# Attention output projection: evacuation shared between the Scalar and Vector engines, weight splits issued earlier, and PE work reordered around it

A Trainium2 kernel in raw Bass, reviewed for correctness before it was run.

## The reference

~~~python
import math
import jax, jax.numpy as jnp
from jax import lax
import numpy as np
D_MODEL = 1024
BATCH = 1
SEQ = 256
DEPTH = 2
N_MIXERS = 2
N_META = 16
D_FF = 2816
CONV_WIDTH = 3
HEAD_DIM = 64
V_DIM = 2 * HEAD_DIM
N_HEADS = D_MODEL // (2 * HEAD_DIM)
ROT_DIM = HEAD_DIM // 4
ROPE_THETA = 500000.0
Q_BLOCK = 128
FRONT_PAD = Q_BLOCK - N_META
N_CONV_LAYERS = (DEPTH + N_MIXERS - 1) // N_MIXERS
N_ATTN_LAYERS = DEPTH // N_MIXERS
NORM_EPS = 1e-6
SUBLN_EPS = 1e-5
NEG_INF = -1e30
def rms_norm(t, g, eps=NORM_EPS):
    t32 = t.astype(jnp.float32)
    t32 = t32 * lax.rsqrt(jnp.mean(t32 * t32, axis=-1, keepdims=True) + eps)
    return t32.astype(t.dtype) * g.astype(t.dtype)
def swiglu(h, w_gu, w_down):
    g, u = jnp.split(h @ w_gu, 2, axis=-1)
    return (jax.nn.silu(g) * u) @ w_down
def short_conv_mixer(h, w_in, conv_w, w_out):
    b, c, xt = jnp.split(h @ w_in, 3, axis=-1)
    u = c * xt
    u = lax.conv_general_dilated(
        u, conv_w[:, None, :].astype(u.dtype),
        window_strides=(1,), padding=((CONV_WIDTH - 1, 0),),
        dimension_numbers=('NWC', 'WIO', 'NWC'),
        feature_group_count=u.shape[-1])
    return (b * u) @ w_out
def partial_rope(t, cos, sin):
    half = ROT_DIM // 2
    t1 = t[..., :half]
    t2 = t[..., half:ROT_DIM]
    c = cos[None, :, None, None, :]
    s = sin[None, :, None, None, :]
    return jnp.concatenate([t1 * c - t2 * s, t1 * s + t2 * c, t[..., ROT_DIM:]], axis=-1)
def diff_attention_mixer(h, w_qkv, lam_p, subln_g, w_o, lambda_init):
    bsz, seq_len, d = h.shape
    dt = h.dtype
    q, k, v = jnp.split(h @ w_qkv, 3, axis=-1)
    q = q.reshape(bsz, seq_len, N_HEADS, 2, HEAD_DIM)
    k = k.reshape(bsz, seq_len, N_HEADS, 2, HEAD_DIM)
    v = v.reshape(bsz, seq_len, N_HEADS, V_DIM)
    pos = jnp.arange(seq_len, dtype=jnp.float32)
    inv_freq = ROPE_THETA ** (-jnp.arange(0, ROT_DIM, 2, dtype=jnp.float32) / ROT_DIM)
    ang = pos[:, None] * inv_freq[None, :]
    cos = jnp.cos(ang).astype(dt)
    sin = jnp.sin(ang).astype(dt)
    q = partial_rope(q, cos, sin)
    k = partial_rope(k, cos, sin)
    q = jnp.pad(q, ((0, 0), (FRONT_PAD, 0), (0, 0), (0, 0), (0, 0))).transpose(0, 2, 3, 1, 4)
    k = jnp.pad(k, ((0, 0), (FRONT_PAD, 0), (0, 0), (0, 0), (0, 0))).transpose(0, 2, 3, 1, 4)
    v = jnp.pad(v, ((0, 0), (FRONT_PAD, 0), (0, 0), (0, 0))).transpose(0, 2, 1, 3)
    lp = seq_len + FRONT_PAD
    lam32 = lam_p.astype(jnp.float32)
    lam = (jnp.exp(jnp.sum(lam32[0] * lam32[1])) - jnp.exp(jnp.sum(lam32[2] * lam32[3]))
           + lambda_init)
    scale = HEAD_DIM ** -0.5
    outs = []
    for j in range(lp // Q_BLOCK):
        q0, q1 = j * Q_BLOCK, (j + 1) * Q_BLOCK
        qb = q[:, :, :, q0:q1]
        kb = k[:, :, :, :q1]
        vb = v[:, :, :q1]
        s = jnp.einsum('bhcqd,bhckd->bhcqk', qb, kb).astype(jnp.float32) * scale
        qi = jnp.arange(q0, q1)[:, None]
        ki = jnp.arange(q1)[None, :]
        mask = (ki <= qi) & (ki >= FRONT_PAD)
        p = jax.nn.softmax(jnp.where(mask, s, NEG_INF), axis=-1)
        a = p[:, :, 0] - lam * p[:, :, 1]
        outs.append(jnp.einsum('bhqk,bhkv->bhqv', a.astype(dt), vb))
    o = jnp.concatenate(outs, axis=2)[:, :, FRONT_PAD:]
    o = rms_norm(o, subln_g, SUBLN_EPS) * (1.0 - lambda_init)
    o = o.transpose(0, 2, 1, 3).reshape(bsz, seq_len, d)
    return o @ w_o
def first_inputs(seed: int = 0) -> dict:
    key = jax.random.key(seed)
    ks = jax.random.split(key, 20)
    def nrm(k, shape, scale):
        return jax.random.normal(k, shape, jnp.float32) * scale
    def gains(k, shape):
        return 1.0 + nrm(k, shape, 0.02)
    D = D_MODEL
    return {
        'x': nrm(ks[0], (BATCH, SEQ, D), 1.0),
        'meta_tokens': nrm(ks[1], (N_META, D), 1.0),
        'ln_ffn1': gains(ks[2], (DEPTH, 2, D)),
        'ffn1_w_gu': nrm(ks[3], (DEPTH, D, 2 * D_FF), D ** -0.5),
        'ffn1_w_down': nrm(ks[4], (DEPTH, D_FF, D), D_FF ** -0.5),
        'ln_mix': gains(ks[5], (DEPTH, 2, D)),
        'conv_w_in': nrm(ks[6], (N_CONV_LAYERS, D, 3 * D), D ** -0.5),
        'conv_w': nrm(ks[7], (N_CONV_LAYERS, CONV_WIDTH, D), CONV_WIDTH ** -0.5),
        'conv_w_out': nrm(ks[8], (N_CONV_LAYERS, D, D), D ** -0.5),
        'attn_w_qkv': nrm(ks[9], (N_ATTN_LAYERS, D, 3 * D), D ** -0.5),
        'attn_lambda': nrm(ks[10], (N_ATTN_LAYERS, 4, HEAD_DIM), 0.1),
        'attn_subln_g': gains(ks[11], (N_ATTN_LAYERS, V_DIM)),
        'attn_w_o': nrm(ks[12], (N_ATTN_LAYERS, D, D), D ** -0.5),
        'ln_ffn2': gains(ks[13], (DEPTH, 2, D)),
        'ffn2_w_gu': nrm(ks[14], (DEPTH, D, 2 * D_FF), D ** -0.5),
        'ffn2_w_down': nrm(ks[15], (DEPTH, D_FF, D), D_FF ** -0.5),
    }
def first_block(x, meta_tokens, ln_ffn1, ffn1_w_gu, ffn1_w_down, ln_mix,
              conv_w_in, conv_w, conv_w_out, attn_w_qkv, attn_lambda,
              attn_subln_g, attn_w_o, ln_ffn2, ffn2_w_gu, ffn2_w_down):
    bsz = x.shape[0]
    meta = jnp.broadcast_to(meta_tokens.astype(x.dtype)[None], (bsz, N_META, x.shape[-1]))
    h = jnp.concatenate([meta, x], axis=1)
    for i in range(DEPTH):
        f = swiglu(rms_norm(h, ln_ffn1[i, 0]), ffn1_w_gu[i], ffn1_w_down[i])
        h = h + 0.5 * rms_norm(f, ln_ffn1[i, 1])
        hn = rms_norm(h, ln_mix[i, 0])
        j = i // N_MIXERS
        if i % N_MIXERS == 0:
            m = short_conv_mixer(hn, conv_w_in[j], conv_w[j], conv_w_out[j])
        else:
            lambda_init = 0.8 - 0.6 * math.exp(-0.3 * i)
            m = diff_attention_mixer(hn, attn_w_qkv[j], attn_lambda[j],
                                     attn_subln_g[j], attn_w_o[j], lambda_init)
        h = h + rms_norm(m, ln_mix[i, 1])
        f = swiglu(rms_norm(h, ln_ffn2[i, 0]), ffn2_w_gu[i], ffn2_w_down[i])
        h = h + 0.5 * rms_norm(f, ln_ffn2[i, 1])
    return h[:, N_META:]
HGRN_HEADS = 4
HGRN_KEY = 128
HGRN_VAL = 128
HGRN_KW = HGRN_HEADS * HGRN_KEY
HGRN_VW = HGRN_HEADS * HGRN_VAL
HGRN_CHUNK = 64
POOL_WINDOWS = (2, 4, 8, 16)
POOL_GROUP = 128
POOL_WIDTH = POOL_GROUP * len(POOL_WINDOWS)
FOX_HEADS = 16
FOX_HEAD_DIM = 64
FOX_WIDTH = FOX_HEADS * FOX_HEAD_DIM
FOX_BLOCK = 128
EVEN_IN = 2 * HGRN_KW + 2 * HGRN_VW + 2 * POOL_WIDTH
EVEN_MIX = HGRN_VW + POOL_WIDTH
ODD_IN = 4 * FOX_WIDTH + FOX_HEADS
N_EVEN = (DEPTH + 1) // 2
N_ODD = DEPTH // 2
EPS = 1e-6
def rms_norm_2(x, g):
    xf = x.astype(jnp.float32)
    y = xf * lax.rsqrt(jnp.mean(xf * xf, axis=-1, keepdims=True) + EPS)
    return (y * g.astype(jnp.float32)).astype(x.dtype)
def hgrn2_chunked(q, k, v, logf):
    b_, s_, h_, kd = q.shape
    vd = v.shape[-1]
    nc = s_ // HGRN_CHUNK
    def to_chunks(t):
        return t.reshape(b_, nc, HGRN_CHUNK, h_, t.shape[-1]).transpose(1, 0, 3, 2, 4)
    causal = jnp.tril(jnp.ones((HGRN_CHUNK, HGRN_CHUNK), dtype=bool))
    def step(state, inp):
        qc, kc, vc, gc = inp
        cum = jnp.cumsum(gc, axis=2)
        diff = cum[:, :, :, None, :] - cum[:, :, None, :, :]
        decay = jnp.where(causal[:, :, None], jnp.exp(jnp.minimum(diff, 0.0)), 0.0)
        scores = jnp.einsum('bhtk,bhsk,bhtsk->bhts', qc, kc, decay)
        out = (jnp.einsum('bhts,bhsv->bhtv', scores, vc)
               + jnp.einsum('bhtk,bhkv->bhtv', qc * jnp.exp(cum), state))
        last = cum[:, :, -1:, :]
        state = (jnp.exp(last[:, :, 0, :])[..., None] * state
                 + jnp.einsum('bhsk,bhsv->bhkv', kc * jnp.exp(last - cum), vc))
        return state, out
    s0 = jnp.zeros((b_, h_, kd, vd), jnp.float32)
    _, out = lax.scan(step, s0, (to_chunks(q), to_chunks(k), to_chunks(v), to_chunks(logf)))
    return out.transpose(1, 0, 3, 2, 4).reshape(b_, s_, h_, vd)
def multiscale_pool(u):
    b_, s_, _ = u.shape
    groups = u.reshape(b_, s_, len(POOL_WINDOWS), POOL_GROUP)
    csum = jnp.cumsum(groups, axis=1)
    csum = jnp.concatenate([jnp.zeros_like(csum[:, :1]), csum], axis=1)
    pos = jnp.arange(s_)
    outs = []
    for gi, w in enumerate(POOL_WINDOWS):
        cg = csum[:, :, gi]
        lagged = jnp.concatenate([jnp.zeros((b_, w - 1, POOL_GROUP), cg.dtype), cg[:, :s_ - w + 1]], axis=1)
        count = jnp.minimum(pos + 1, w).astype(cg.dtype)[None, :, None]
        outs.append((cg[:, 1:] - lagged) / count - groups[:, :, gi])
    return jnp.stack(outs, axis=2)
def even_mixer(h, w_in, lower, onorm_g, pool_w, pool_scale, w_out):
    b_, s_, _ = h.shape
    proj = (h @ w_in).astype(jnp.float32)
    cuts = [HGRN_KW, 2 * HGRN_KW, 2 * HGRN_KW + HGRN_VW, 2 * HGRN_KW + 2 * HGRN_VW,
            2 * HGRN_KW + 2 * HGRN_VW + POOL_WIDTH]
    q, f, i, g_a, u, g_b = jnp.split(proj, cuts, axis=-1)
    lb = lower.astype(jnp.float32)
    forget = lb + (1.0 - lb) * jax.nn.sigmoid(f)
    logf = jnp.log(forget)
    key = 1.0 - forget
    kh = lambda t: t.reshape(b_, s_, HGRN_HEADS, HGRN_KEY)
    o_a = hgrn2_chunked(kh(q), kh(key), i.reshape(b_, s_, HGRN_HEADS, HGRN_VAL), kh(logf))
    o_a = rms_norm_2(o_a, onorm_g.reshape(HGRN_HEADS, HGRN_VAL)).reshape(b_, s_, HGRN_VW) * jax.nn.silu(g_a)
    pooled = multiscale_pool(u)
    o_b = jnp.einsum('bsgc,gcd->bsgd', pooled, pool_w.astype(jnp.float32)).reshape(b_, s_, POOL_WIDTH)
    o_b = o_b * pool_scale.astype(jnp.float32) * jax.nn.silu(g_b)
    mixed = jnp.concatenate([o_a, o_b], axis=-1).astype(h.dtype)
    return mixed @ w_out
def odd_mixer(h, w_in, b_f, qnorm_g, knorm_g, w_out):
    b_, s_, _ = h.shape
    proj = (h @ w_in).astype(jnp.float32)
    q, k, v, g, fl = jnp.split(proj, [FOX_WIDTH, 2 * FOX_WIDTH, 3 * FOX_WIDTH, 4 * FOX_WIDTH], axis=-1)
    hd = lambda t: t.reshape(b_, s_, FOX_HEADS, FOX_HEAD_DIM)
    q = rms_norm_2(hd(q), qnorm_g).transpose(0, 2, 1, 3)
    k = rms_norm_2(hd(k), knorm_g).transpose(0, 2, 1, 3)
    v = hd(v).transpose(0, 2, 1, 3)
    logf = jax.nn.log_sigmoid(fl + b_f.astype(jnp.float32))
    cumf = jnp.cumsum(logf, axis=1).transpose(0, 2, 1)
    scale = FOX_HEAD_DIM ** -0.5
    outs = []
    for blk in range(s_ // FOX_BLOCK):
        q0 = blk * FOX_BLOCK
        q1 = q0 + FOX_BLOCK
        logits = (jnp.einsum('bhqd,bhkd->bhqk', q[:, :, q0:q1], k[:, :, :q1]) * scale
                  + cumf[:, :, q0:q1, None] - cumf[:, :, None, :q1])
        mask = jnp.arange(q0, q1)[:, None] >= jnp.arange(q1)[None, :]
        probs = jax.nn.softmax(jnp.where(mask, logits, -jnp.inf), axis=-1)
        outs.append(jnp.einsum('bhqk,bhkd->bhqd', probs, v[:, :, :q1]))
    o = jnp.concatenate(outs, axis=2).transpose(0, 2, 1, 3).reshape(b_, s_, FOX_WIDTH)
    o = o * jax.nn.silu(g)
    return o.astype(h.dtype) @ w_out
def second_inputs(seed: int = 0) -> dict:
    key = jax.random.key(seed)
    ks = jax.random.split(key, 16)
    nrm = jax.random.normal
    f32 = jnp.float32
    return {
        'x': nrm(ks[0], (BATCH, SEQ, D_MODEL), f32),
        'c': nrm(ks[1], (BATCH, D_MODEL), f32),
        'norm_g': 1.0 + 0.05 * nrm(ks[2], (DEPTH, D_MODEL), f32),
        'ada_w': 0.5 * D_MODEL ** -0.5 * nrm(ks[3], (DEPTH, D_MODEL, 3 * D_MODEL), f32),
        'ada_b': 0.02 * nrm(ks[4], (DEPTH, 3 * D_MODEL), f32),
        'hgrn_lb': 0.1 * nrm(ks[5], (DEPTH + 1, HGRN_KW), f32),
        'even_w_in': D_MODEL ** -0.5 * nrm(ks[6], (N_EVEN, D_MODEL, EVEN_IN), f32),
        'hgrn_onorm_g': 1.0 + 0.05 * nrm(ks[7], (N_EVEN, HGRN_VW), f32),
        'pool_w': POOL_GROUP ** -0.5 * nrm(ks[8], (N_EVEN, len(POOL_WINDOWS), POOL_GROUP, POOL_GROUP), f32),
        'pool_scale': 1.0 + 0.05 * nrm(ks[9], (N_EVEN, POOL_WIDTH), f32),
        'even_w_out': EVEN_MIX ** -0.5 * nrm(ks[10], (N_EVEN, EVEN_MIX, D_MODEL), f32),
        'odd_w_in': D_MODEL ** -0.5 * nrm(ks[11], (N_ODD, D_MODEL, ODD_IN), f32),
        'fox_b_f': jax.random.uniform(ks[12], (N_ODD, FOX_HEADS), f32, 1.0, 4.0),
        'fox_qnorm_g': 1.0 + 0.05 * nrm(ks[13], (N_ODD, FOX_HEAD_DIM), f32),
        'fox_knorm_g': 1.0 + 0.05 * nrm(ks[14], (N_ODD, FOX_HEAD_DIM), f32),
        'odd_w_out': FOX_WIDTH ** -0.5 * nrm(ks[15], (N_ODD, FOX_WIDTH, D_MODEL), f32),
    }
def second_block(x, c, norm_g, ada_w, ada_b, hgrn_lb, even_w_in, hgrn_onorm_g, pool_w, pool_scale,
              even_w_out, odd_w_in, fox_b_f, fox_qnorm_g, fox_knorm_g, odd_w_out):
    lower = jnp.cumsum(jax.nn.softmax(hgrn_lb.astype(jnp.float32), axis=0), axis=0)
    cond = jax.nn.silu(c)
    for l in range(DEPTH):
        mod = cond @ ada_w[l] + ada_b[l]
        shift, scale, gate = jnp.split(mod, 3, axis=-1)
        h = rms_norm_2(x, norm_g[l]) * (1.0 + scale[:, None, :]) + shift[:, None, :]
        j = l // 2
        if l % 2 == 0:
            y = even_mixer(h, even_w_in[j], lower[l], hgrn_onorm_g[j], pool_w[j], pool_scale[j], even_w_out[j])
        else:
            y = odd_mixer(h, odd_w_in[j], fox_b_f[j], fox_qnorm_g[j], fox_knorm_g[j], odd_w_out[j])
        x = x + gate[:, None, :] * y
    return x
def setup_inputs(seed=0):
    out = dict(first_inputs(seed))
    for name, value in second_inputs(seed + 1).items():
        if name != "x":
            out[name + "_2"] = value
    return out
def reference(
    x, meta_tokens, ln_ffn1, ffn1_w_gu, ffn1_w_down, ln_mix, conv_w_in, conv_w, conv_w_out,
    attn_w_qkv, attn_lambda, attn_subln_g, attn_w_o, ln_ffn2, ffn2_w_gu, ffn2_w_down, c_2,
    norm_g_2, ada_w_2, ada_b_2, hgrn_lb_2, even_w_in_2, hgrn_onorm_g_2, pool_w_2, pool_scale_2,
    even_w_out_2, odd_w_in_2, fox_b_f_2, fox_qnorm_g_2, fox_knorm_g_2, odd_w_out_2,
):
    x = first_block(
        x, meta_tokens, ln_ffn1, ffn1_w_gu, ffn1_w_down, ln_mix, conv_w_in, conv_w, conv_w_out,
        attn_w_qkv, attn_lambda, attn_subln_g, attn_w_o, ln_ffn2, ffn2_w_gu, ffn2_w_down,
    )
    return second_block(
        x, c_2, norm_g_2, ada_w_2, ada_b_2, hgrn_lb_2, even_w_in_2, hgrn_onorm_g_2, pool_w_2,
        pool_scale_2, even_w_out_2, odd_w_in_2, fox_b_f_2, fox_qnorm_g_2, fox_knorm_g_2,
        odd_w_out_2,
    )
_drawn_inputs = setup_inputs
def setup_inputs(seed=0):
    import zlib
    import numpy as np
    out = dict(_drawn_inputs(seed))
    spreads = {}
    factors = {'attn_subln_g': 4.893,
     'ln_ffn2': 3.231,
     'norm_g_2': 5.641,
     'ada_b_2': 5.787,
     'hgrn_lb_2': 8.0,
     'hgrn_onorm_g_2': 8.0,
     'pool_scale_2': 8.0,
     'fox_b_f_2': 4.202,
     'fox_qnorm_g_2': 8.0,
     'fox_knorm_g_2': 8.0}
    for name, (base, spread) in spreads.items():
        noise = np.random.default_rng([zlib.crc32(name.encode()), seed]).standard_normal(out[name].shape)
        drawn = base * np.exp(spread * noise) if base else spread * noise
        out[name] = __import__('jax').numpy.asarray(drawn.astype(out[name].dtype))
    for name, factor in factors.items():
        out[name] = (out[name] * factor).astype(out[name].dtype)
    return out
~~~

## The kernel before

This version passed the check below.

Parts that the change does not touch are left out, as marked.

~~~python
import numpy as np
import concourse.bass as bass
from concourse import mybir
from contextlib import ExitStack
F32 = mybir.dt.float32
F32R = mybir.dt.float32r
I32 = mybir.dt.int32
BF16 = mybir.dt.bfloat16
ALU = mybir.AluOpType
ACT = mybir.ActivationFunctionType
AX = mybir.AxisListType
P = 128
D = 1024
DC = D // P
META = 16
SEQ = 256
T = META + SEQ
FF = 2816
FC = FF // P
HALF = FC // 2
W8, W11 = DC * P, HALF * P
SLOTS = 4
HEADS = 8
LEVELS = 7
LAMBDA_INIT = 0.8 - 0.6 * float(np.exp(-0.3))
NEG = -1e30
STAGES = [("gu0", 11), ("dn0", 4), ("cin", 6), ("cout", 2), ("gu1", 11), ("dn1", 4),
          ("gu2", 11), ("dn2", 4), ("ain", 6), ("aout", 2), ("gu3", 11), ("dn3", 4),
          ("ein", 6), ("eout", 2), ("oin", 8), ("oout", 2)]
QUADS = dict(STAGES)
FIRST_QUAD = {}
# ... lines 32 to 35 left out
ALL_QUADS = _q
# ... lines 37 to 46 left out
REAL = ("aout", "resa", "pre3", "gu3", "dn3", "res3", "pree", "ein", "preo", "oin")
# ... lines 48 to 61 left out
N_PARAMS = _n
# ... lines 63 to 66 left out
N_CONSTS = _n
# ... lines 68 to 82 left out
def build(nc, w8, w11, ada_w, params_in, consts_in, masks_in, pool_w, bands_in, fl_w, x_in, out):
    ctx = ExitStack()
    with ctx:
        def sb(name, shape, dt=F32):
            return ctx.enter_context(nc.sbuf_tensor(name, shape, dt))
        def sem(name):
            return ctx.enter_context(nc.semaphore(name))
# ... lines 90 to 120 left out
        KA = P + META
        SCORE_AT = ((T, 0, KA), (0, KA, T))
# ... lines 123 to 153 left out
        HG_BANK = (0, 1, 2, 3, 6, 7, 0, 1, 2, 3, 6, 7, 2, 3, 6, 7)
        HG_PLACE = (4, 5, 6, 7, 0, 1, 2, 3, 12, 13, 14, 15, 20, 21, 22, 23)
        HG_CHUNKS = (4, 5, 6, 7, 0, 1, 2, 3)
        PAIRS, GATES = 8, 8
        k_n = arena[:, 0:SEQ]
        BIAS = P + SEQ
# ... lines 160 to 181 left out
        bank = [ctx.enter_context(nc.psum_tensor(f"bank{i}", [P, 512], F32)) for i in range(8)]
        STAT, ADA = bank[4], bank[5]
        ADA_COLS, ADA_STEP = 64, 32
# ... lines 185 to 198 left out
        CH = [str(c) for c in range(DC)]
# ... lines 200 to 214 left out
        ENTER_ACT = (["hi0", "hi1", "sq0", "sq1"] + [f"{a}{c + e}" for c in (2, 4, 6) for a in ("hi", "sq") for e in (0, 1)])
        ENTER_VEC = ["t0", "h0", "t1", "h1", "lo0", "t2", "h2", "lo1", "t4", "h4", "lo2", "lo3", "t6", "h6",
# ... lines 217 to 220 left out
            return f"h{c}" if c < 2 else f"h{c - c % 2}"
        def declare_res(n):
            pe.phase(n, ["ss"])
            act.phase(n, ["ln", "r"])
        def declare_enter(n):
            act.phase(n, ENTER_ACT)
            vec.phase(n, ENTER_VEC)
        def declare_stat(n):
            act.phase(n + "s", ["ln", "r"])
            pool.phase(n, ["tr0", "tr1", "tr2"])
            pe.phase(n, ["ss"])
        def declare_ffn(k):
            g, d = f"gu{k}", f"dn{k}"
            if k == 0:
                act.phase("pre0", [f"hi{c}" for c in range(DC)] + [f"sq{c}" for c in range(DC)])
                vec.phase("pre0", [f"lo{c}" for c in range(DC)])
            act.phase(g + "q", ["am"])
            declare_stat(f"pre{k}")
            act.phase(g + "r", ["silu0", "silu1", "hi0", "hi1"])
            vec.phase(g + "q", ["a0", "a1", "ar", "tg0", "ur0", "tg1", "ur1", "full0", "lo0", "full1", "lo1"])
            act.phase(g, ["silu0", "hi0", "am", "silu1", "hi1"], 10)
            vec.phase(g, ["tg0", "ur0", "full0", "lo0", "a0", "a1", "ar", "tg1", "ur1", "full1", "lo1"], 10)
            act.phase(d + "a", ["am"])
            act.phase(d, ["sq0", "f0", "sq1", "f1"], 4)
            pool.phase(d, ["zero"])
            pool.phase(d + "s", ["add0", "add1"], 3)
            pool.phase(d + "t", ["add0"])
            vec.phase(d, ["a0", "a1", "ar"])
            declare_res(f"res{k}")
            pe.phase(d, ["ada"])
        def pool_adds(n):
            return 6 if n == "aout" else 7
        def declare_out1(n, res):
            act.phase(n, ["sq0", "f0", "sq1", "f1", "sq2", "f2", "sq3", "f3"], 2)
            pool.phase(n, ["zero"] + [f"add{o}" for o in range(pool_adds(n))])
            declare_res(res)
        def gu_step(steps, g, step, i):
            if isinstance(i, int) and i == 0:
                first = g + "q" if steps is vec or step == "am" else g + "r"
                return steps.at(first, step)
            return steps.at(g, step, i - 1)
        declare_ffn(0)
        declare_enter("prec")
        vec.phase("mod0", ["mod"])
        declare_stat("prec")
        vec.phase("cin0", [a for u in range(4) for a in [f"e{u}"] + (["u0", "w20", "w10", "w00", "full0", "lo0"] if u == 2 else [])])
        for u in range(4, 4 * QUADS["cin"]):
            c = u // 3
            vec.phase(f"cin{u}", [f"e{u}"] + ([f"u{c}", f"w2{c}", f"w1{c}", f"w0{c}", f"full{c}", f"lo{c}"] if u % 3 == 2 else []))
        act.phase("conv", [f"hi{c}" for c in CH])
        declare_out1("cout", "resc")
        declare_enter("pre1")
        declare_ffn(1)
        declare_enter("pre2")
        vec.phase("mod1", ["mod"])
        declare_ffn(2)
        pool.phase("swap", ["z"])
        vec.phase("attc", ["ib", "cb"])
        declare_enter("prea")
        vec.phase("mod2", ["mod"])
        act.phase("first", ["q", "k"])
        pool.phase("prea", ["tr0", "tr1", "tr2"])
        UNITS = SLOTS * QUADS["ain"]
        PERIODS = range(HEADS + 3)
        def head(h):
            return 0 <= h < HEADS
        vec.phase("att", ["cr", "sr"])
# ... lines 288 to 343 left out
        SQ_ORDER = {"pree": (0, 5, 1, 6, 2, 3, 4, 7), "preo": tuple(range(DC))}
# ... lines 345 to 358 left out
        HG_VEC = [f"{a}{h}" for h in range(4) for a in ("fg", "key", "fm")] + [f"q{h}" for h in range(4)] + ["dg0", "dg1"]
# ... lines 360 to 372 left out
        FOX_PERIODS = range(PAIRS + 3)
# ... lines 374 to 437 left out
        GAIN = {"pre0": ("ln_ffn1", 0), "res0": ("half", 0), "prec": ("ln_mix", 0), "resc": ("ln_mix", 8),
                "pre1": ("ln_ffn2", 0), "res1": ("half", 1), "pre2": ("ln_ffn1", 16), "res2": ("half", 2),
                "prea": ("ln_mix", 16), "resa": ("ln_mix", 24), "pre3": ("ln_ffn2", 16), "res3": ("half", 3)}
        def gain(phase, c):
            name, first = GAIN[phase]
            return half_g[:, first, c:c + 1] if name == "half" else par(name, first + c)
        IN_PRE = {"gu0": "pre0", "cin": "prec", "gu1": "pre1", "gu2": "pre2", "ain": "prea", "gu3": "pre3",
                  "ein": "pree", "oin": "preo"}
        EARLY = {"aout": (3, slice(0, 6 * P), slice(6 * P, W8)), "oout": (3, slice(0, 6 * P), slice(6 * P, W8)),
                 "eout": (2, slice(4 * P, W8), slice(0, 4 * P))}
        def out1_bank(stage, i, s):
            if stage == "eout":
                return bank[((6, 7, 0, 1), (2, 3, 5, 6))[i][s]]
# ... lines 451 to 462 left out
        def _(sp):
            sp.dma_start(prm[:, :], params_in).then_inc(params_in_, 16)
            def load_tables():
# ... lines 466 to 469 left out
                sp.dma_start(work[:, :, :], bands_in).then_inc(tables_in, 16)
            def load(stage, i, halfway=None):
                src, n = (w11, W11) if wide(stage) else (w8, W8)
                q = FIRST_QUAD[stage] + i
# ... lines 474 to 522 left out
        def _(sc):
            def split_hi(stage, i, s, cols=None):
                cols = cols or slice(0, W11 if wide(stage) else W8)
                q = FIRST_QUAD[stage] + i
# ... lines 527 to 530 left out
            def split_early(stage, s, *done):
# ... lines 532 to 534 left out
                return sc.activation(w_hi[:, s, cols], raw[:, s, cols], ACT.Copy)
            def split_next(stage, i, s):
                if stage in EARLY and i == 0 and s < EARLY[stage][0]:
                    split_hi(stage, 1, s, EARLY[stage][2])
# ... lines 539 to 550 left out
            def rsqrt(phase, src, dst, scale, eps, ready):
# ... lines 552 to 555 left out
                sc.activation(dst, ln_t[:, 0:n], ACT.Exp, scale=-0.5).then_inc(act.step(phase, "r"), 1)
            def res_norm(phase):
                n = width(phase)
                rsqrt(phase, STAT[:, 0:n], r_t[:, 0:n], 1.0 / D, eps6, (pe.sem, pe.at(phase, "ss")))
            def upper(phase, c):
                ts, n = toks(phase), width(phase)
                sc.activation(x_hi[:, c, 0:n], h[:, c, ts], ACT.Copy, scale=gain(phase, c)).then_inc(act.step(phase, f"hi{c}"), 1)
            def square(phase, c):
                ts, n = toks(phase), width(phase)
                sc.activation(sq8[:, c, 0:n], h[:, c, ts], ACT.Square).then_inc(act.step(phase, f"sq{c}"), 1)
            def enter(phase, stage):
                for step in ENTER_ACT:
# ... lines 568 to 584 left out
            def pre_square(phase, c, ready):
                sc.wait_ge(*ready)
                sc.activation(sq8[:, c, 0:SEQ], h[:, c, META:T], ACT.Square).then_inc(act.step(phase, f"sq{c}"), 1)
            def pre_rms(phase):
                rsqrt(phase, STAT[:, 0:SEQ], r_t[:, 0:SEQ], 1.0 / D, eps6, (pe.sem, pe.at(phase, "ss7")))
# ... lines 590 to 599 left out
            def ffn(k):
# ... lines 601 to 631 left out
                def dn_quad(i):
                    q = FIRST_QUAD[d] + i
                    for p in range(2):
# ... lines 635 to 637 left out
                        if not isinstance(i, int) or i > 0:
                            sc.wait_ge(pool.sem, pool.at(d + "s", f"add{p}", i - 1))
                        sc.activation(sq[:, p, 0:n], bank[2 * p][:, 0:n], ACT.Square).then_inc(act.step(d, f"sq{p}"), 1)
                        sc.activation(f[:, bass.ds(o, 1), 0:n].rearrange("p a t -> p (a t)"), bank[2 * p][:, 0:n],
                                      ACT.Copy, scale=half_g[:, first, bass.ds(o, 1)]).then_inc(act.step(d, f"f{p}"), 1)
# ... lines 643 to 646 left out
            def evacuate(stage, n, t0=0):
# ... lines 648 to 654 left out
                quads(stage, quad)
            def out1(stage, res):
                n = width(stage)
                for i in range(2):
                    q = FIRST_QUAD[stage] + i
                    for s in range(SLOTS):
                        o = SLOTS * i + s
                        sc.wait_ge(unit_done, SLOTS * q + s + 1)
                        if o >= 2:
                            sc.wait_ge(pool.sem, pool.at(stage, f"add{o - 2}"))
                        sc.activation(sq[:, o % 2, 0:n], out1_bank(stage, i, s)[:, 0:n], ACT.Square).then_inc(act.step(stage, f"sq{s}"), 1)
                        sc.activation(f[:, o, 0:n], out1_bank(stage, i, s)[:, 0:n], ACT.Copy, scale=gain(res, o)).then_inc(act.step(stage, f"f{s}"), 1)
                        if o < 7:
                            split_next(stage, i, s)
                res_norm(res)
            def split_quads(stage, after=None):
                def quad(i):
                    for s in range(SLOTS):
# ... lines 673 to 724 left out
            def raw_k(h):
                att_done(3 * h + 1)
                sc.activation(k_raw[h % 2], bank[(3 * h + 1) % 2][:, 0:T], ACT.Copy).then_inc(act.step(f"k{h}", "k"), 1)
            def attn_t(h):
                sc.wait_ge(pe.sem, pe.at(f"tr{h}", "tr"))
                sc.activation(atm[0:META, :], bank[7][0:META, 0:SEQ], ACT.Copy).then_inc(act.step(f"at{h}", "atm"), 1)
                sc.activation(at1, bank[7][:, SEQ:2 * SEQ], ACT.Copy).then_inc(act.step(f"at{h}", "at1"), 1)
                sc.activation(at2, bank[3][:, 0:P], ACT.Copy).then_inc(act.step(f"at{h}", "at2"), 1)
            def out_square(h):
                sc.wait_ge(pe.sem, pe.at(f"o{h}", "o"))
                sc.activation(sq[:, 0, 0:SEQ], bank[3][:, P:P + SEQ], ACT.Square).then_inc(act.step(f"osq{h}", "osq"), 1)
            def values(h):
                sc.wait_ge(pe.sem, pe.at(f"s{h}", "vt"))
# ... lines 738 to 753 left out
                sc.wait_ge(vec.sem, vec.at(f"full{h}", "full"))
                sc.activation(a_hi[:, h, META:T], head_out, ACT.Copy).then_inc(act.step(f"hi{h}", "hi"), 1)
            def early_hi(phase, s):
                split_early("aout", s, pe.sem, pe.at("early", f"u{s}")).then_inc(act.step(phase, f"hi{s}"), 1)
            for p in PERIODS:
                u = 3 * p
                if head(p) and p:
                    raw_q(p)
                    att_split(u)
                if p == 1:
                    token_norm("prea", bank[4])
                if head(p - 3):
                    upper_out(p - 3)
                if p == HEADS + 1:
                    early_hi("early", 0)
                    early_hi("early", 1)
                if head(p) and p:
                    raw_k(p)
                    att_split(u + 1)
                if head(p - 2):
                    attn_t(p - 2)
                if p == HEADS + 1:
                    early_hi("early2", 2)
                if head(p):
                    att_split(u + 2)
                if head(p - 2):
                    out_square(p - 2)
                if head(p - 1):
                    values(p - 1)
                if head(p - 2):
                    out_norm(p - 2)
                if head(p - 1):
                    exps(p - 1)
            out1("aout", "resa")
            enter("pre3", "gu3")
            ffn(3)
            split_hi("ein", 0, 3)
            for c in SQ_ORDER["pree"]:
                if c >= 5:
                    pre_square("pree", c, (pool.sem, pool.at("res3", f"h{c}")))
                else:
                    pre_square("pree", c, (vec.sem, vec.at("res3", h_step(c))))
            pre_rms("pree")
            for c in range(DC):
                pre_upper("pree", c)
            sc.preload_act_table(ACT.Sigmoid)
            def hg_done(v):
                sc.wait_ge(unit_done, SLOTS * FIRST_QUAD["ein"] + v + 1)
            def hg_split(v):
                split_next("ein", v // SLOTS - 1, v % SLOTS)
            def hg_evict(v):
                hg_done(v)
                func = ACT.Sigmoid if v < 4 else ACT.Copy if v < 8 else ACT.Silu
                sc.activation(hg[HG_PLACE[v]], bank[HG_BANK[v]][:, 0:SEQ], func).then_inc(act.step("hg", f"e{v}"), 1)
            for v in range(3):
                hg_split(v + 4)
                hg_evict(v)
            hg_evict(3)
            hg_split(7)
            for v in range(4, 16):
                if v == 8:
                    sc.preload_act_table(ACT.Silu)
                hg_evict(v)
                hg_split(v + 4)
            sc.preload_act_table_set("natural_log_exp_and_others")
            sc.wait_ge(pe.sem, pe.at("hg", f"lv{LEVELS}"))
            sc.activation(xt[:, :, 0:256], bank[5][:, :].rearrange("p (a b) -> p a b", a=2), ACT.Copy
# ... lines 821 to 832 left out
            def hg_square(phase, j):
                sc.wait_ge(pe.sem, pe.at("hg", f"pv{j}"))
                sc.activation((silu_t, sq)[j][:, :, 0:SEQ], bank[4 + j][:, :].rearrange("p (a t) -> p a t", a=2), ACT.Square
                              ).then_inc(act.step(phase, f"sq{j}"), 1)
            def hg_rms(j):
                if j:
# ... lines 839 to 891 left out
            def fox_square(name, j, u, e):
                sc.wait_ge(act.sem, act.at(f"c{u}", "c"))
                if j:
                    sc.wait_ge(vec.sem, vec.at(f"fsq{j - 1}", "lo"))
                sc.activation(sq[:, e, 0:SEQ], fox_unit(u), ACT.Square).then_inc(act.step(f"{name}{j}", "sq"), 1)
            def fox_rms(j):
                if j:
# ... lines 899 to 965 left out
        def _(ve):
            def split_lo(stage, i, s, cols=None):
                cols = cols or slice(0, W11 if wide(stage) else W8)
                q = FIRST_QUAD[stage] + i
# ... lines 970 to 972 left out
            def split_early(stage, s, *done):
                ve.wait_ge(*done)
                cols = EARLY[stage][1]
                return ve.tensor_tensor(w_lo[:, s, cols], raw[:, s, cols], w_hi[:, s, cols].bitcast(F32), ALU.subtract)
            def split_next(stage, i, s):
                if stage in EARLY and i == 0 and s < EARLY[stage][0]:
                    split_lo(stage, 1, s, EARLY[stage][2])
# ... lines 980 to 1109 left out
            def add_halves(stage):
# ... lines 1111 to 1117 left out
                quads(stage, quad)
            def evac_out1(stage):
                for o in range(7):
                    split_next(stage, o // SLOTS, o % SLOTS)
# ... lines 1122 to 1125 left out
            for k, (name, first) in enumerate([("ln_ffn1", 8), ("ln_ffn2", 8), ("ln_ffn1", 24), ("ln_ffn2", 24)]):
                ve.tensor_scalar(half_g[:, k, :], par(name, first, 8), 0.5, None, ALU.mult
                                 ).then_inc(vec.step("setup", f"half{k}"), 1)
            ve.tensor_scalar(sub_g[:, :], par("subln_g"), 1.0 - LAMBDA_INIT, None, ALU.mult).then_inc(vec.step("setup", "subg"), 1)
            ve.tensor_scalar(gq[:, :], par("qnorm_g"), 0.125, None, ALU.mult).then_inc(vec.step("setup", "gq"), 1)
            row = [par("hgrn_lb", 4 * i, 4) for i in range(3)]
            ve.tensor_tensor(lbm[:, :], row[0], row[1], ALU.max).then_inc(vec.step("setup", "lbm"), 1)
# ... lines 1133 to 1150 left out
            own("setup", "lamd")
            ve.tensor_scalar(neg_lam[:, :], neg_lam[:, :], -LAMBDA_INIT, None, ALU.add).then_inc(vec.step("setup", "laml"), 1)
            split_lo("gu0", 0, 0)
            for c in range(DC):
# ... lines 1155 to 1162 left out
            def conv_chunk(phase, c):
# ... lines 1164 to 1166 left out
                own(phase, f"u{c}")
                ve.tensor_scalar(c_, x_, par("conv_w", 16 + c), None, ALU.mult).then_inc(vec.step(phase, f"w2{c}"), 1)
                for back in (1, 2):
                    own(phase, f"w{3 - back}{c}")
# ... lines 1171 to 1235 left out
            def maxima(h):
# ... lines 1237 to 1242 left out
                own(f"max{h}", "mB1")
                ve.tensor_scalar(small[:, 8:12], small[:, 0:4], -0.125, None, ALU.mult).then_inc(vec.step(f"max{h}", "n"), 1)
            def softmax(h):
                r = small[:, 24:28]
                ve.wait_ge(act.sem, act.at(f"e{h}", "eB1"))
                ve.reciprocal(r, small[:, 16:20]).then_inc(vec.step(f"soft{h}", "r"), 1)
                own(f"soft{h}", "r")
                ve.tensor_scalar(r[:, 2:4], r[:, 2:4], neg_lam[:, :], None, ALU.mult).then_inc(vec.step(f"soft{h}", "l"), 1)
                own(f"soft{h}", "l")
                for b, (at, n) in enumerate(((0, KA), (KA, T))):
                    e0, e1 = probs[:, 0, at:at + n], probs[:, 1, at:at + n]
                    ve.tensor_scalar(e1, e1, r[:, 2 + b:3 + b], None, ALU.mult).then_inc(vec.step(f"soft{h}", "bA" if b == 0 else "bB"), 1)
                    own(f"soft{h}", "bA" if b == 0 else "bB")
                    ve.scalar_tensor_tensor(e0, e0, r[:, b:b + 1], e1, ALU.mult, ALU.add
# ... lines 1257 to 1262 left out
                                        ).then_inc(vec.step(f"full{h}", "full"), 1)
            def lower_out(h):
                ve.wait_ge(act.sem, act.at(f"hi{h}", "hi"))
                ve.tensor_tensor(a_lo[:, h, META:T], head_out, a_hi[:, h, META:T].bitcast(F32), ALU.subtract
                                 ).then_inc(vec.step(f"lo{h}", "lo"), 1)
            for p in PERIODS:
                u = 3 * p
                if head(p - 2):
                    softmax(p - 2)
                if head(p):
                    att_split(u)
                if head(p - 3):
                    lower_out(p - 3)
                if p == HEADS + 1:
                    for s in range(3):
                        split_early("aout", s, act.sem, act.at("early2" if s == 2 else "early", f"hi{s}")
                                    ).then_inc(vec.step("early", f"lo{s}"), 1)
                if head(p - 1):
                    rope(p - 1)
                if head(p):
                    att_split(u + 1)
                    if p > 1:
                        value(p)
                    elif p == 1:
                        value(0)
                        value(1)
                    att_split(u + 2)
                if head(p - 1):
                    maxima(p - 1)
                if head(p - 2):
                    full_out(p - 2)
            def own_b(phase, step, i):
                ve.wait_ge(vec_b.sem, vec_b.at(phase, step, i))
            evac_out1("aout")
            enter("resa", "pre3", "gu3")
            ffn(3)
            ve.wait_ge(act.sem, act.at("res3", "r"))
            for c in (0, 1, 2):
                normed("res3", c, SEQ)
                added("res3", c, slice(META, T), SEQ)
            ve.tensor_tensor(f[:, 4, 0:SEQ], f[:, 4, 0:SEQ], r_t[:, 0:SEQ], ALU.mult).then_inc(vec.step("res3", "t4"), 1)
            own("res3", "t4")
            ve.tensor_tensor(h[:, 4, META:T], f[:, 4, 0:SEQ], h[:, 4, META:T], ALU.add).then_inc(vec.step("res3", "h4"), 1)
            add_mod(3)
            split_lo("ein", 0, 3)
            pre("pree")
            ar2 = arena[:, 0:32 * SEQ]
            key, qp = ar2[:, 24 * SEQ:28 * SEQ], ar2[:, 28 * SEQ:32 * SEQ]
            st = arena[:, 0:4 * SEQ]
            def hg_split(v):
                split_next("ein", v // SLOTS - 1, v % SLOTS)
            def hg_forget(h_):
                f_, key_ = hg[4 + h_], hg[24 + h_]
                ve.wait_ge(act.sem, act.at("hg", f"e{h_}"))
                ve.tensor_scalar(f_, f_, lb[:, 1, h_:h_ + 1], lb[:, 0, h_:h_ + 1], ALU.mult, ALU.add
                                 ).then_inc(vec.step("hg", f"fg{h_}"), 1)
                own("hg", f"fg{h_}")
                ve.tensor_scalar(key_, f_, -1.0, 1.0, ALU.mult, ALU.add).then_inc(vec.step("hg", f"key{h_}"), 1)
                own("hg", f"key{h_}")
                ve.tensor_scalar(f_, f_, 1.0, None, ALU.min).then_inc(vec.step("hg", f"fm{h_}"), 1)
            def hg_query(h_):
                ve.wait_ge(act.sem, act.at("hg", f"e{4 + h_}"))
                own("hg", f"fm{h_}")
                ve.tensor_tensor(hg[28 + h_], hg[h_], hg[4 + h_], ALU.mult).then_inc(vec.step("hg", f"q{h_}"), 1)
            hg_split(4)
            hg_split(5)
            hg_forget(0)
# ... lines 1330 to 1443 left out
            for u in range(GATES):
                fox_split_lo(u)
                if u == 3:
                    ve.wait_ge(pe.sem, pe.at("fl", "fl"))
                    ve.tensor_scalar(z, bank[2][0:16, 0:SEQ], par("b_f")[0:16, :], None, ALU.add).then_inc(vec.step("fl", "z"), 1)
                    own("fl", "z")
                    ve.tensor_scalar(nz, z, -1.0, None, ALU.mult).then_inc(vec.step("fl", "nz"), 1)
                    own("fl", "nz")
                    ve.tensor_tensor(az, z, nz, ALU.max).then_inc(vec.step("fl", "az"), 1)
                if u == 4:
# ... lines 1454 to 1458 left out
                    own("cum", "cum")
                    ve.tensor_scalar(ncum, cum, -1.0, None, ALU.mult).then_inc(vec.step("cum", "ncum"), 1)
                    own("cum", "ncum")
                    ve.tensor_copy(bias_parts[:, 0, P:BIAS], ncum).then_inc(vec.step("cum", "b0"), 1)
# ... lines 1463 to 1472 left out
            def fox_squares(j):
                ve.wait_ge(act.sem, act.at(f"fk{j}", "sq"))
                if j:
                    ve.wait_ge(pe.sem, pe.at(f"fn{j - 1}", "n"))
                ve.tensor_copy(fsq_hi, sq[:, :, 0:SEQ]).then_inc(vec.step(f"fsq{j}", "hi"), 1)
                own(f"fsq{j}", "hi")
                ve.tensor_tensor(fsq_lo, sq[:, :, 0:SEQ], fsq_hi.bitcast(F32), ALU.subtract).then_inc(vec.step(f"fsq{j}", "lo"), 1)
            def fox_softmax(j):
                ve.wait_ge(act.sem, act.at(f"fe{j}", "e1B"))
# ... lines 1482 to 1495 left out
            def fox_maxima(j):
# ... lines 1497 to 1502 left out
                own(f"fm{j}", "m1B")
                ve.tensor_scalar(small[:, 8:12], small[:, 0:4], -1.0, None, ALU.mult).then_inc(vec.step(f"fm{j}", "n"), 1)
            def fox_full(j):
                ve.wait_ge(pe.sem, pe.at(f"fo{j}", "o"))
# ... lines 1507 to 1540 left out
        def _(gp):
# ... lines 1542 to 1550 left out
            def ffn_sums(k, prev):
# ... lines 1552 to 1554 left out
                def add(i, p, phase, j):
                    gp.wait_ge(act.sem, act.at(d, f"sq{p}", i))
                    gp.tensor_tensor(sq_sum[:, 0:n], sq_sum[:, 0:n], sq[:, p, 0:n], ALU.add
                                     ).then_inc(pool.step(phase, f"add{p}"), 1)
# ... lines 1559 to 1562 left out
                add(3, 0, d + "t", 0)
            def out1(stage, prev):
                n = width(stage)
                zero(stage, prev)
                for o in range(pool_adds(stage)):
                    gp.wait_ge(act.sem, act.at(stage, f"sq{o % 4}", o // 4))
                    gp.tensor_tensor(sq_sum[:, 0:n], sq_sum[:, 0:n], sq[:, o % 2, 0:n], ALU.add).then_inc(pool.step(stage, f"add{o}"), 1)
                    gp.wait_ge(pool.sem, pool.at(stage, f"add{o}"))
# ... lines 1571 to 1612 left out
        def _(te):
# ... lines 1614 to 1618 left out
            def quads(stage, body):
                body(0)
                with te.Fori(1, QUADS[stage]) as i:
                    body(i)
            def project(stage, n, src_hi, src_lo, free, after=None, k_ready=None, t0=0, halfway=None):
                def quad(i):
                    q = FIRST_QUAD[stage] + i
# ... lines 1626 to 1686 left out
            def pre(phase, chunks):
                n = width(phase)
                for c in chunks:
                    te.wait_ge(act.sem, act.at(phase, f"sq{c}"))
                    te.matmul(STAT[:, 0:n], ones[:, :], sq8[:, c, 0:n], start=(c == 0), stop=(c == DC - 1)
                              ).then_inc(pe.step(phase, f"ss{c}"), 1)
# ... lines 1693 to 1705 left out
            def res_last(phase, last_sq):
                n = width(phase)
                te.wait_ge(act.sem, last_sq)
                te.matmul(STAT[:, 0:n], ones[:, :], sq[:, 1, 0:n], start=False, stop=True).then_inc(pe.step(phase, "ss"), 1)
            def ffn(k):
                g, d = f"gu{k}", f"dn{k}"
# ... lines 1712 to 1795 left out
            first_quad("prea", "ain", T)
            def ain_unit(u, between=None):
                te.wait_ge(w_lo_ready, SLOTS * FIRST_QUAD["ain"] + u + 1)
                if u >= 6:
# ... lines 1800 to 1810 left out
            def scores(h):
# ... lines 1812 to 1829 left out
                te.transpose(bank[5][0:META, 2 * P:3 * P], v_t[b][:, 0:META], ident).then_inc(pe.step(f"s{h}", "vt"), 1)
            def attn_t(h):
                te.wait_ge(vec.sem, vec.at(f"soft{h}", "aB"))
                if h:
# ... lines 1834 to 1845 left out
                te.matmul(dst, vn[:, 0, :], at1, start=False, stop=False)
                te.matmul(dst[:, P:SEQ], vn[:, 1, :], at2, start=False, stop=True).then_inc(pe.step(f"o{h}", "o"), 1)
            def square_sum(h):
                te.wait_ge(act.sem, act.at(f"osq{h}", "osq"))
                te.matmul(bank[7][:, 0:SEQ], ones[:, :], sq[:, 0, 0:SEQ], start=True, stop=True).then_inc(pe.step(f"oss{h}", "oss"), 1)
            def early_part(s, heads):
                te.wait_ge(vec.sem, vec.at("early", f"lo{s}"))
                te.wait_ge(act.sem, act.at(f"e{HEADS - 1}", "eB1"))
                for k in heads:
                    product(out1_bank("aout", 1, s)[:, 0:SEQ], s, k, a_hi[:, k, META:T], a_lo[:, k, META:T], k == 0, False)
            def aout_part(units, heads, step=None):
                for s in units:
                    te.wait_ge(w_lo_ready, SLOTS * FIRST_QUAD["aout"] + s + 1)
                for k in heads:
                    te.wait_ge(vec.sem, vec.at(f"lo{k}", "lo"))
                    for s in units:
                        last = product(out1_bank("aout", 0, s)[:, 0:SEQ], s, k, a_hi[:, k, META:T], a_lo[:, k, META:T],
                                       k == 0, k == DC - 1)
                        if k == DC - 1:
                            last.then_inc(unit_done, 1)
                        if step:
                            last.then_inc(pe.step(step, f"u{s}"), 1)
            te.wait_ge(tables_in, 80)
            def first_sum():
                te.wait_ge(act.sem, act.at("first", "k"))
                te.wait_ge(pool.sem, pool.at("prea", "tr2"))
                te.matmul(bank[4][:, 0:T], ones[:, :], sq8[:, 0, :], start=True, stop=True).then_inc(pe.step("prea", "ss"), 1)
            ain_unit(4, first_sum)
            ain_unit(5)
            scores(0)
            for p in range(2, HEADS):
                ain_unit(3 * p)
                ain_unit(3 * p + 1)
                attn_t(p - 2)
                ain_unit(3 * p + 2)
                head_sum(p - 2)
                scores(p - 1)
                square_sum(p - 2)
            last = HEADS - 1
            te.wait_ge(vec.sem, vec.at(f"v{last}", "v"))
            aout_part((0, 1), range(0, 5))
            attn_t(last - 1)
            aout_part((2,), range(0, 5))
            head_sum(last - 1)
            scores(last)
            square_sum(last - 1)
            te.wait_ge(act.sem, act.at(f"vn{last}", "vm"))
            aout_part((0, 1), range(5, 6), "early")
            aout_part((3,), range(0, 6))
            aout_part((2,), range(5, 6), "early")
            attn_t(last)
            aout_part((0, 1, 2, 3), range(6, 7))
            head_sum(last)
            early_part(0, range(0, 3))
            square_sum(last)
            early_part(0, range(3, 6))
            early_part(1, range(0, 6))
            aout_part((0, 1, 2, 3), range(7, 8))
            def aout_last():
                for s in range(SLOTS):
                    if s == 2:
                        early_part(2, range(0, 6))
                    te.wait_ge(w_lo_ready, SLOTS * FIRST_QUAD["aout"] + SLOTS + s + 1)
                    for k in range(6 if s < 3 else 0, DC):
                        if s == 3 and k == 5:
                            te.wait_ge(act.sem, act.at("aout", "f0", 1))
                            res_most("resa", pool.at("aout", "add5"))
                            te.wait_ge(act.sem, act.at("aout", "sq2", 1))
                            te.matmul(STAT[:, 0:SEQ], ones[:, :], sq[:, 0, 0:SEQ], start=False, stop=False)
                        last = product(out1_bank("aout", 1, s)[:, 0:SEQ], s, k, a_hi[:, k, META:T], a_lo[:, k, META:T],
                                       k == 0, k == DC - 1)
                    last.then_inc(unit_done, 1)
                keep_clock(1, bank[1])
                res_last("resa", act.at("aout", "sq3", 1))
                keep_clock(10, bank[1])
            aout_last()
            first_quad("pre3", "gu3", SEQ)
            ffn(3)
            pre("pree", SQ_ORDER["pree"])
            keep_clock(8, bank[3])
            first_quad("pree", "ein", SEQ, (bank[0], bank[1], bank[2]))
            def hg_unit(v):
                te.wait_ge(w_lo_ready, SLOTS * FIRST_QUAD["ein"] + v + 1)
                if v >= 6:
                    te.wait_ge(act.sem, act.at("hg", f"e{v - 6 if v < 12 else v - 4}"))
                unit("ein", bank[HG_BANK[v]], v % SLOTS, SEQ)
            def hg_tokens(dst, v, blk):
                te.wait_ge(w_lo_ready, SLOTS * FIRST_QUAD["ein"] + v + 2)
                s = v % SLOTS
                ts = slice(blk * P, (blk + 1) * P)
                out_ = dst[:, blk * SEQ:(blk + 1) * SEQ].rearrange("p (a n) -> p a n", a=2)
                for k in range(DC):
                    ks = slice(k * P, (k + 1) * P)
                    te.matmul(out_, x_hi[:, k, ts], w_hi[:, s:s + 2, ks], start=k == 0, stop=False)
                    te.matmul(out_, x_lo[:, k, ts], w_hi[:, s:s + 2, ks], start=False, stop=False)
                    last = te.matmul(out_, x_hi[:, k, ts], w_lo[:, s:s + 2, ks], start=False, stop=k == DC - 1)
                if blk:
                    last.then_inc(unit_done, 2)
            ar = arena[:, 0:32 * SEQ]
# ... lines 1945 to 1984 left out
            def hg_sums(j):
                te.wait_ge(act.sem, act.at(("hg", "hg2")[j], f"sq{j}"))
                for e in range(2):
                    last = te.matmul(bank[2 + j][:, e * SEQ:(e + 1) * SEQ], ones[:, :], (silu_t, sq)[j][:, e, 0:SEQ], start=True, stop=True)
# ... lines 1989 to 2181 left out
EVEN_ODD = np.concatenate([np.arange(0, 16, 2), np.arange(1, 16, 2)])
# ... lines 2183 to 2230 left out
def layout(i):
# ... lines 2232 to 2238 left out
    p = {
# ... lines 2240 to 2245 left out
        "qnorm_g": np.tile(i["fox_qnorm_g_2"][0], 2)[:, None], "knorm_g": np.tile(i["fox_knorm_g_2"][0], 2)[:, None],
# ... lines 2247 to 2258 left out
def kernel(**inputs):
# ... lines 2260 to 2263 left out
    args = [nc.dram_tensor(n, a.shape, mybir.dt.from_np(a.dtype), kind="ExternalInput").ap() for n, a in arrays.items()]
    out = nc.dram_tensor("out", (P, DC, SEQ), F32, kind="ExternalOutput").ap()
# ... lines 2266 to 2270 left out
~~~

## The change

The change shortens the end of the attention mixer. ScalarE keeps only the squares of the eight `aout` units, while VectorE makes the gain-scaled copies into `f`, so the two passes over each PSUM result run on two engines. Both engines split the second quad's weights before they evacuate the first quad. PE runs the third early partial product before waiting for those weights, and in period 2 it issues `ain_unit(8)` ahead of `attn_t(0)` to fill a stall.

~~~diff
--- before.py
+++ after.py
@@ -250,9 +250,13 @@
             pe.phase(d, ["ada"])
         def pool_adds(n):
             return 6 if n == "aout" else 7
         def declare_out1(n, res):
-            act.phase(n, ["sq0", "f0", "sq1", "f1", "sq2", "f2", "sq3", "f3"], 2)
+            if n == "aout":
+                act.phase(n, ["sq0", "sq1", "sq2", "sq3"], 2)
+                vec.phase(n, ["f0", "f1", "f2", "f3"], 2)
+            else:
+                act.phase(n, ["sq0", "f0", "sq1", "f1", "sq2", "f2", "sq3", "f3"], 2)
             pool.phase(n, ["zero"] + [f"add{o}" for o in range(pool_adds(n))])
             declare_res(res)
         def gu_step(steps, g, step, i):
             if isinstance(i, int) and i == 0:
@@ -783,9 +787,23 @@
                 if head(p - 2):
                     out_norm(p - 2)
                 if head(p - 1):
                     exps(p - 1)
-            out1("aout", "resa")
+            def aout_square(i, s):
+                o = SLOTS * i + s
+                sc.wait_ge(unit_done, SLOTS * (FIRST_QUAD["aout"] + i) + s + 1)
+                if o >= 2:
+                    sc.wait_ge(pool.sem, pool.at("aout", f"add{o - 2}"))
+                sc.activation(sq[:, o % 2, 0:SEQ], out1_bank("aout", i, s)[:, 0:SEQ], ACT.Square).then_inc(act.step("aout", f"sq{s}"), 1)
+            for s in range(SLOTS):
+                split_next("aout", 0, s)
+            for s in range(SLOTS):
+                aout_square(0, s)
+            for s in range(SLOTS):
+                aout_square(1, s)
+                if s < 3:
+                    split_next("aout", 1, s)
+            res_norm("resa")
             enter("pre3", "gu3")
             ffn(3)
             split_hi("ein", 0, 3)
             for c in SQ_ORDER["pree"]:
@@ -1292,9 +1310,22 @@
                 if head(p - 2):
                     full_out(p - 2)
             def own_b(phase, step, i):
                 ve.wait_ge(vec_b.sem, vec_b.at(phase, step, i))
-            evac_out1("aout")
+            def aout_scaled(i, s):
+                o = SLOTS * i + s
+                ve.wait_ge(unit_done, SLOTS * (FIRST_QUAD["aout"] + i) + s + 1)
+                ve.tensor_scalar(f[:, o, 0:SEQ], out1_bank("aout", i, s)[:, 0:SEQ], gain("resa", o), None, ALU.mult
+                                 ).then_inc(vec.step("aout", f"f{s}"), 1)
+            for s in range(SLOTS):
+                split_next("aout", 0, s)
+            for s in range(SLOTS):
+                aout_scaled(0, s)
+            for s in range(SLOTS):
+                aout_scaled(1, s)
+                if s < 3:
+                    split_next("aout", 1, s)
+            own("aout", "f3", 1)
             enter("resa", "pre3", "gu3")
             ffn(3)
             ve.wait_ge(act.sem, act.at("res3", "r"))
             for c in (0, 1, 2):
@@ -1875,10 +1906,14 @@
             scores(0)
             for p in range(2, HEADS):
                 ain_unit(3 * p)
                 ain_unit(3 * p + 1)
-                attn_t(p - 2)
-                ain_unit(3 * p + 2)
+                if p == 2:
+                    ain_unit(3 * p + 2)
+                    attn_t(p - 2)
+                else:
+                    attn_t(p - 2)
+                    ain_unit(3 * p + 2)
                 head_sum(p - 2)
                 scores(p - 1)
                 square_sum(p - 2)
             last = HEADS - 1
@@ -1901,15 +1936,15 @@
             early_part(0, range(3, 6))
             early_part(1, range(0, 6))
             aout_part((0, 1, 2, 3), range(7, 8))
             def aout_last():
+                early_part(2, range(0, 6))
                 for s in range(SLOTS):
-                    if s == 2:
-                        early_part(2, range(0, 6))
                     te.wait_ge(w_lo_ready, SLOTS * FIRST_QUAD["aout"] + SLOTS + s + 1)
                     for k in range(6 if s < 3 else 0, DC):
                         if s == 3 and k == 5:
-                            te.wait_ge(act.sem, act.at("aout", "f0", 1))
+                            te.wait_ge(act.sem, act.at("aout", "sq0", 1))
+                            te.wait_ge(vec.sem, vec.at("aout", "f0", 1))
                             res_most("resa", pool.at("aout", "add5"))
                             te.wait_ge(act.sem, act.at("aout", "sq2", 1))
                             te.matmul(STAT[:, 0:SEQ], ones[:, :], sq[:, 0, 0:SEQ], start=False, stop=False)
                         last = product(out1_bank("aout", 1, s)[:, 0:SEQ], s, k, a_hi[:, k, META:T], a_lo[:, k, META:T],
~~~

## The check

The check is the build for the chip, then a run in the instruction-level simulator with its race detector on. The run must end, and the outputs must be finite and agree with the reference within bounds. The ways it can end:

A. it passes
B. a data race: two accesses to the same memory (SBUF, PSUM or DRAM) that nothing orders, a PSUM bank conflict among them
C. a semaphore race: a wait that different increments can meet, or an increment or clear that is not ordered with a wait and can change what the wait sees
D. deadlock or hang: instructions wait on each other for ever, whether the build finds the cycle, the simulator stops, or the run times out
E. NaN or inf turns up in an output or on the way
F. wrong values: finite, but they differ from the reference by more than the check allows
G. a read of memory that was never written or still holds another tile's data, or an access out of bounds
H. the build refuses the kernel: no space, an operand or instruction that the hardware rules do not allow, or a check of the builder such as low-precision accumulation
I. the chip stops the program with an error

## The review, before the run

**PSUM banks of the eight aout units (least trusted).** Before, ScalarE read each bank twice in program order, first `sq`, then `f`. Now `aout_square(i, s)` and `aout_scaled(i, s)` both read `out1_bank("aout", i, s)[:, 0:SEQ]`. Both are released by the same value, `unit_done >= SLOTS * (FIRST_QUAD["aout"] + i) + s + 1`.

ScalarE additionally waits only for `add{o - 2}` from Pool. VectorE waits for no `act` step of "aout", and ScalarE waits for no `vec` step of "aout". The split handshakes do order some pairs loosely: VectorE's low split of slot 3 follows ScalarE's high split. That high split precedes `aout_square(0, 0)`, so the two reads of one bank stay unordered.

Each read takes roughly 0.35 to 0.4 µs on all 128 partitions, and both engines walk units 0 to 3 in the same order. The Trainium skill's PSUM page counts a ScalarE read against a VectorE read of one bank and quadrant as a collision. In the code shown, ScalarE and VectorE reads of one bank are otherwise chained: the exponentials follow the maxima, and `out1` used one engine. A bank check that counts reads fires here; one that needs a writer does not.

**Bank reuse by quad 1.** The old order put each `split_next("aout", 0, s)` after unit s was evacuated, so `w_lo_ready` for quad 1 implied free quad 0 banks. Now all four splits precede evacuation, and `early_part(2, ...)` precedes every such wait. This is safe only if units (1,2) and (1,3) use no quad 0 bank.
- The bank table is hidden. Attention usage suggests units 0 and 1 in banks 0 and 1, and unit 3 in bank 5.
- Units (1,0) and (1,1) would then sit in the score banks, which leaves 3 and 7 for (1,2) and (1,3).
- PE has already waited for `lo7`, which follows the last reads of 3 and 7. This is probably safe.

**STAT.** `res_most` writes bank 4 after `sq0,1` on ScalarE, `f0,1` on VectorE and `add5`. That covers all of quad 0 and unit (1,0) on both engines. `keep_clock(1, bank[1])` is covered if bank 1 holds a quad 0 unit.

**Weight slots.** The hoisted splits have no visible `unit_done` wait in front. `hg_split(4)` is already called before `hg_evict(0)`, so `split_hi` must carry its own wait. Split order is unchanged: four for i=0, then three for i=1.

**f.** VectorE writes it and `own("aout", "f3", 1)` precedes `enter`, so the read is ordered. Earlier users are ordered through `unit_done`, since PE waited for `lo7`, which waited for ScalarE's `hi7`.

**sq and Pool.** Square o waits for `add{o-2}`; o=7 needs `add5`, the last of six. Pool's `sq{o % 4}`, `o // 4` still matches the four-step, two-trip phase. PE reads `sq[:, 0]` after `sq2,1` and `sq[:, 1]` after `sq3,1`.

**Counts.** ScalarE emits 8 increments for 4 steps × 2 trips, and VectorE emits 8 for the same. The order agrees with the declaration.

**Next stage's banks.** `gu3` matmuls wait for x values made after `h0`, which VectorE computes after its `f3` wait. Safe.

**Period 2.** `ain_unit(8)` needs weights split in period 1 and the evacuation of an earlier unit. Neither depends on `attn_t(0)`, so no cycle appears.

**Deadlock at the tail.** PE stops at unit (1,3), k=5, for `sq2,1`, `f0,1` and `add5`. These need only units (1,0) to (1,2), already issued. No cycle.

**Numerics and shapes.** The fp32 multiply by a `[P,1]` gain matches the old `Copy` with scale. Each VectorE instruction has one PSUM input. Whether `own` accepts a third argument is not shown.

Chances: A 0.35, B 0.55, C 0.01, D 0.03, E 0.01, F 0.02, G 0.01, H 0.02, I 0.00.

Forecast: B

## The result

The version failed with a data race.

~~~text
PsumBankConflict: PSUM bank conflict (core 0): DVE READ(bank0) and the earlier Activation READ(bank0) both use PSUM bank 0, partitions 0-31, and nothing orders them: the earlier instruction is Activation instruction #961 and engine DVE is only synchronized with Activation instructions through #960. Two engines may not access one 2048-byte PSUM bank within the same 32-partition quadrant at the same time, reads included and whether or not their bytes overlap (here partitions 0-127 on Activation and 0-127 on DVE): the bank is one single-ported RAM per partition and the hardware does not arbitrate. On trn2 the NEFF runs to completion and NRT reports TRAINIUM_NC_ERROR_TYPE_PSUM_COLLISION (NRT_EXEC_COMPLETED_WITH_ERR, code 1004), a colliding read can return corrupted data and a colliding Activation or DVE write is mostly dropped; measured for every pairing of a PE write, an Activation read or write and a DVE read or write in one block, clean across quadrants and across banks. Order the two with a semaphore wait, or put them on different banks. (neuron-cc's scheduler fences such pairs, in a pass concourse does not run; Tile serializes the accesses to each PSUM bank.)
Prior Instruction I-2580 : ACT Activation wait:S[unit_done]>=237 out=[dt.float32@sq_set:[[544, 128], [1, 256]]] in=[dt.float32@bank0_set:[[512, 128], [1, 256]], 0, 1, 0] func=ActivationFunctionType.Square  update:S[scalar_steps]++1
Current Instruction I-5179 : DVE TensorScalarPtr wait:S[unit_done]>=237 out=[dt.float32@arena_set+6528:[[8704, 128], [1, 256]]] in=[dt.float32@bank0_set:[[512, 128], [1, 256]], dt.float32@prm_set+56:[[220, 128], [1, 1]]] op0=AluOpType.mult reverse0=False op1=AluOpType.bypass reverse1=False apply_transpose=False is_tensor_scalar_addr=False is_scalar_tensor_tensor=False is_tensor_tensor_scan=False negate_second_output=False  update:S[vector_steps]++1
~~~

## The repair

A later version passed the same check. Against the failing version:

~~~diff
--- before.py
+++ after.py
@@ -1307,19 +1307,19 @@
                     att_split(u + 2)
                 if head(p - 1):
                     maxima(p - 1)
                 if head(p - 2):
                     full_out(p - 2)
             def own_b(phase, step, i):
                 ve.wait_ge(vec_b.sem, vec_b.at(phase, step, i))
             def aout_scaled(i, s):
                 o = SLOTS * i + s
-                ve.wait_ge(unit_done, SLOTS * (FIRST_QUAD["aout"] + i) + s + 1)
+                ve.wait_ge(act.sem, act.at("aout", f"sq{s}", i))
                 ve.tensor_scalar(f[:, o, 0:SEQ], out1_bank("aout", i, s)[:, 0:SEQ], gain("resa", o), None, ALU.mult
                                  ).then_inc(vec.step("aout", f"f{s}"), 1)
             for s in range(SLOTS):
                 split_next("aout", 0, s)
             for s in range(SLOTS):
                 aout_scaled(0, s)
             for s in range(SLOTS):
                 aout_scaled(1, s)
                 if s < 3:
~~~

## Why

**The fault.** The change gives each finished PSUM result of the `aout` stage two readers on two engines. ScalarE's `aout_square` waits with `sc.wait_ge(unit_done, SLOTS * (FIRST_QUAD["aout"] + i) + s + 1)` and squares `out1_bank("aout", i, s)[:, 0:SEQ]`. VectorE's `aout_scaled` waits with `ve.wait_ge(unit_done, SLOTS * (FIRST_QUAD["aout"] + i) + s + 1)` and multiplies the same slice by the gain. Each wait orders its own engine behind the matmuls. Neither orders the two engines against each other, since both are released by the same value.

**The arithmetic of the message.** The stages before `aout` have 11 + 4 + 6 + 2 + 11 + 4 + 11 + 4 + 6 = 59 quads. The first unit therefore waits for 4 × 59 + 0 + 1 = 237, counting quads from zero. Both printed instructions carry `wait:S[unit_done]>=237`, so they are the reads of `i = 0`, `s = 0`. One is the Square into `sq`, the other the multiply by a `[P,1]` scalar out of `prm`. Both read 256 columns of bank 0 on partitions 0 to 127.

The message says DVE is synchronized with Activation only through #960, while the Square is #961. This fits the code. Ahead of `aout_scaled(0, 0)` VectorE runs the low splits `split_next("aout", 0, s)`, which consume ScalarE's high splits. On ScalarE those high splits stand directly before `aout_square(0, 0)`. So #960 is most likely the last of them, and the ordering VectorE inherits stops one instruction short of the Square. The instruction list is not printed, so the identity of #960 is inferred.

**Why the version before passed.** There `out1` issued the Square and the scaled Copy on ScalarE, one after the other. VectorE's `evac_out1` evacuated nothing, judging by its printed lines. The conflict is born with the move of the Copy to VectorE.

The other units have the same shape: in the `aout` evacuation as printed, no VectorE wait names a `sq` step and no ScalarE wait names an `f` step. The run stopped at the first, so whether each of the other seven would also be reported is not run.

**The repair.** One line changes. VectorE now waits with `ve.wait_ge(act.sem, act.at("aout", f"sq{s}", i))` in place of `unit_done`. The increment is attached to the Square itself, so the multiply starts only after the Square has finished reading the bank. The matmul ordering is not lost, because the Square had waited for `unit_done`.

This cures the fault and does not merely silence the check: the Square and the multiply of one unit can no longer overlap. VectorE follows at least one Square behind ScalarE, so the two engines can still work on neighbouring units at once.

The new wait closes no cycle. A Square waits for `unit_done` and for Pool's `add{o - 2}`. Pool's adds wait for Squares and for Pool's own steps in the lines printed. In the lines printed, none of these waits for an `f` step except PE's wait for `f0` of the second trip, which stands in the last unit, after the unit that `f0` needs.

**What has nothing to do with it.** The repair keeps everything else of the change: the two step lists in `declare_out1`, the splits moved ahead of the evacuation, `early_part(2, range(0, 6))` moved to the top of `aout_last`, PE's two waits before `res_most`, and the `ain_unit`/`attn_t` swap at `p == 2`. The repaired version passed the same check with all of them.

The opposite order, with ScalarE waiting for VectorE's `f` step, would also separate the two reads; it is not run.

## On a chip

It would probably do harm: the Trainium skill's PSUM page reports that a ScalarE read overlapping a VectorE read in one bank and quadrant raises PSUM_COLLISION (status 1004) and that colliding readers mostly get wrong data, which here would damage `sq` or `f`. This rests on that page and on the tool message, which names the same error and says that a colliding read can return corrupted data. This kernel was not run on a chip, and whether the two reads overlap in a given unit depends on when each engine reaches its wait, though both wait for the same `unit_done` value (ScalarE, from the third unit on, for a Pool add as well).

## The review in hindsight

The review was right. The step that decided it was comparing the two wait lists: "VectorE waits for no `act` step of "aout", and ScalarE waits for no `vec` step of "aout"". It then tested an indirect ordering, the split handshakes, and found that the one ahead of the first unit ends before `aout_square(0, 0)`. That matches the message, where DVE is synchronized through #960 and the Square is #961.

One hedge was not needed: "A bank check that counts reads fires here; one that needs a writer does not." The check's own list names a PSUM bank conflict among the data races. The skill page the review relied on counts reads against reads. The review had also noted that the other ScalarE and VectorE reads of one bank in view are chained. Together these pointed to a check that counts reads, so 0.35 for a pass was generous.

Its other suspicions, such as bank reuse by the second quad and the hoisted splits, were judged safe or probably safe, and the repaired version passed with that code unchanged.

## What to carry to other kernels

When work on one PSUM result is divided between ScalarE and VectorE, look for a semaphore that orders the two readers against each other, not only each behind the matmul. Two waits on the same producer value release both engines together, and two reads of one bank and quadrant by different engines conflict, as a read and a write do. Making the second reader wait for the first reader's completion step orders these two reads and, by way of that reader's own wait, the matmul before them; check as well that the next write of the bank waits for the later reader. Follow indirect orderings to the exact instruction where they end, because one instruction short is enough for a race.
